# A change to a kernel

A Trainium2 kernel in raw Bass. Each change is traced through the code before it is run; then its result is given, and at the end why.

## The inputs

From the reference program:

~~~python
D_MODEL = 1024
BATCH = 1
SEQ = 256
DEPTH = 1
DEC_BATCH = 8
DEC_SEQ = 8
PAST_LEN = 2048
PAGE_SIZE = 128
MIX_WIDTH = D_MODEL
MOBA_HEADS = 8
MOBA_HEAD_DIM = 64
D_MOBA = MOBA_HEADS * MOBA_HEAD_DIM
MOBA_BLOCK = 256
MOBA_TOPK = 3
Q_BLOCK = 32
ROPE_THETA = 500000.0
ROPE_DIMS = MOBA_HEAD_DIM // 4
GLA_HEADS = 4
GLA_DK = 64
GLA_DV = 128
D_GLA_K = GLA_HEADS * GLA_DK
D_GLA = GLA_HEADS * GLA_DV
GLA_GATE_RANK = 16
GLA_GATE_NORM = 16.0
GLA_CHUNK = 64
D_FF = 2816
N_SUBLAYERS = 3
ALPHA = (2.0 * DEPTH) ** 0.25
BETA = (8.0 * DEPTH) ** -0.25
LN_EPS = 1e-5
RMS_EPS = 1e-6
MIX_COLS = (D_MOBA, D_MOBA, D_MOBA, D_GLA_K, D_GLA_K, D_GLA, D_GLA, GLA_GATE_RANK)
MIX_SPLITS = tuple(int(s) for s in np.cumsum(MIX_COLS)[:-1])
D_MIX_IN = int(sum(MIX_COLS))
kernel_name = 'hybrid_moba_gla_macaron_step'
_drawn_inputs = setup_inputs
def setup_inputs(seed: int = 0) -> dict:
    key = jax.random.key(seed)
    ks = jax.random.split(key, 21)
    n_pages = PAST_LEN // PAGE_SIZE
    n_phys = (DEC_BATCH * n_pages * 5) // 4
    def nrm(k, shape, scale):
        return jax.random.normal(k, shape, jnp.float32) * scale
    page_table = jax.random.permutation(ks[5], n_phys)[:DEC_BATCH * n_pages]
    page_table = page_table.reshape(DEC_BATCH, n_pages).astype(jnp.int32)
    return {
        'x_prompt': nrm(ks[0], (BATCH, SEQ, D_MODEL), 1.0),
        'x_sample': nrm(ks[1], (DEC_BATCH, DEC_SEQ, D_MODEL), 1.0),
        'cache_k': nrm(ks[2], (DEPTH, n_phys, PAGE_SIZE, MOBA_HEADS, MOBA_HEAD_DIM), 1.0),
        'cache_v': nrm(ks[3], (DEPTH, n_phys, PAGE_SIZE, MOBA_HEADS, MOBA_HEAD_DIM), 1.0),
        'state_gla': nrm(ks[4], (DEPTH, DEC_BATCH, GLA_HEADS, GLA_DK, GLA_DV), 1.0),
        'page_table': page_table,
        'c_prompt': nrm(ks[6], (BATCH, D_MODEL), 1.0),
        'c_sample': nrm(ks[7], (DEC_BATCH, D_MODEL), 1.0),
        'w_ada': nrm(ks[8], (DEPTH, D_MODEL, 3 * N_SUBLAYERS * D_MODEL), 0.5 * D_MODEL ** -0.5),
        'b_ada': nrm(ks[9], (DEPTH, 3 * N_SUBLAYERS * D_MODEL), 0.01),
        'ln_g': 1.0 + nrm(ks[10], (DEPTH, N_SUBLAYERS, D_MODEL), 0.01),
        'ln_b': nrm(ks[11], (DEPTH, N_SUBLAYERS, D_MODEL), 0.01),
        'w_ffn1_in': nrm(ks[12], (DEPTH, D_MODEL, 2 * D_FF), D_MODEL ** -0.5),
        'w_ffn1_out': nrm(ks[13], (DEPTH, D_FF, D_MODEL), BETA * D_FF ** -0.5),
        'w_mix_in': nrm(ks[14], (DEPTH, D_MODEL, D_MIX_IN), D_MODEL ** -0.5),
        'w_gk_up': nrm(ks[15], (DEPTH, GLA_GATE_RANK, D_GLA_K), GLA_GATE_RANK ** -0.5),
        'b_gk': nrm(ks[16], (DEPTH, D_GLA_K), 0.1),
        'gla_norm_g': 1.0 + nrm(ks[17], (DEPTH, GLA_DV), 0.01),
        'w_mix_out': nrm(ks[18], (DEPTH, MIX_WIDTH, D_MODEL), BETA * MIX_WIDTH ** -0.5),
        'w_ffn2_in': nrm(ks[19], (DEPTH, D_MODEL, 2 * D_FF), D_MODEL ** -0.5),
        'w_ffn2_out': nrm(ks[20], (DEPTH, D_FF, D_MODEL), BETA * D_FF ** -0.5),
    }
def setup_inputs(seed=0):
    import zlib
    import numpy as np
    out = dict(_drawn_inputs(seed))
    spreads = {}
    factors = {'ln_g': 3.106, 'gla_norm_g': 200.0, 'cache_v': 15.89, 'ln_b': 5.512, 'cache_k': 4.979}
    for name, (base, spread) in spreads.items():
        noise = np.random.default_rng([zlib.crc32(name.encode()), seed]).standard_normal(out[name].shape)
        drawn = base * np.exp(spread * noise) if base else spread * noise
        out[name] = __import__('jax').numpy.asarray(drawn.astype(out[name].dtype))
    for name, factor in factors.items():
        out[name] = (out[name] * factor).astype(out[name].dtype)
    return out
~~~

## The kernel

This version passes the check below. Parts that the changes do not touch are left out, as marked.

~~~python
from contextlib import ExitStack
import numpy as np
import concourse.bass as bass
from concourse import mybir
F32 = mybir.dt.float32
F32R = mybir.dt.float32r
I32 = mybir.dt.int32
ALU = mybir.AluOpType
ACT = mybir.ActivationFunctionType
X_AXIS = mybir.AxisListType.X
P = 128
D = 1024
KT = D // P
S = 256
NB, T = 8, 8
NS = NB * T
N = S + NS
TILES = [(0, P), (P, P), (S, NS)]
FF = 2816
FC = FF // P
# ... lines 21 to 23 left out
GP = GH // 2
# ... lines 25 to 33 left out
NC = 1 + NB
# ... lines 35 to 41 left out
GROUPS = RING // 4
QR = H * T
CQ, CK, CV, CQG, CKG, CVG, CGG = 0, 4, 8, 12, 14, 16, 20
NCH = 24
SLOT = 2048
R = 4
A1, F1, O1, A2, MI, MO, F2, O2, END = 0, 8, 52, 68, 74, 86, 90, 112, 128
MI_TILES = [0, 1, 2, 3, 6, 7, 4, 5, 8, 9, 10, 11]
# ... lines 50 to 61 stand in the diff
PAIR_AT = [0, 2, 1, 3] + list(range(4, 18))
ADA_PAIRS = len(PAIR_AT)
def ada_bank(pair):
    return 6 if pair == ADA_PAIRS - 1 else 4 + pair % 2
WSLOTS = [n for n in range(END) if not is_ada(n)]
WPOS = {n: i for i, n in enumerate(WSLOTS)}
PARTS = [0 if is_ada(n) else 1 for n in range(END)]
# ... lines 69 to 74 left out
def parts_before(n):
    return sum(PARTS[:n])
# ... lines 77 to 141 left out
FILLS += [("pick", NPAIR - 1)]
GROUP_AT = {key: n for n, key in enumerate(PAGE_GROUPS)}
FILL_AT = {key: n for n, key in enumerate(FILLS)}
IN_RING, IN_H, IN_M, IN_W = range(GROUPS), GROUPS, GROUPS + 1, GROUPS + 2
# ... lines 146 to 152 stand in the diff
        queue = [b for b in queue if n <= LAST_IN.get(b, n)]
        b = queue.pop(0)
        queue.append(b)
        buf.append(b)
        before.append(last.get(b))
        last[b] = n
    return buf, before, last
BUF, GROUP_BEFORE, LAST_GROUP = place_groups()
# ... lines 161 to 163 left out
def on_act(key):
# ... lines 165 to 175 left out
    return key[0] in ("rg", "nk", "nv", "nvg", "pt", "kd", "sp")
def act_through(n):
    return sum(1 for key in FILLS[:n + 1] if on_act(key))
# ... lines 179 to 182 left out
def shape_constants():
# ... lines 184 to 232 left out
    at, out = {}, []
    w = 0
    for name, a in parts.items():
        at[name] = (w, w + a.shape[1])
# ... lines 237 to 248 left out
def layer_kernel(nc, a, o):
    ctx = ExitStack()
    with ctx:
        def sb(name, shape, dt=F32, where=ctx):
            return where.enter_context(nc.sbuf_tensor(name, shape, dt))
        def sem(name):
            return ctx.enter_context(nc.semaphore(name))
# ... lines 256 to 259 left out
        with ExitStack() as weights:
            raw = sb("raw", [P, R, SLOT], F32, weights)
            wh = sb("wh", [P, 2, SLOT], F32R, weights)
            wl = sb("wl", [P, 2, SLOT], F32R, weights)
        ring = sb("ring", [P, RING, 512])
        kT = sb("kT", [P, 2, HP, 512])
        prob = sb("prob", [P, PAST])
        PT = sb("PT", [P, NPAGE, P])
        X = sb("X", [P, KT, N])
        Z = sb("Z", [P, KT, N])
# ... lines 270 to 275 stand in the diff
        cpk = sb("cpk", [P, KT, 32])
        arow = sb("arow", [P, 2, 256])
        affine = sb("affine", [P, KT, NC])
        prmT = sb("prmT", [P, NPRM])
# ... lines 280 to 297 left out
        with ExitStack() as ffn:
            Gh = sb("Gh", [P, FC, N], F32R, ffn)
            Gl = sb("Gl", [P, FC, N], F32R, ffn)
        with ExitStack() as ends:
# ... lines 302 to 305 left out
            scaled = sb("scaled", [P, KT, N], F32, ends)
            sq = sb("sq", [P, 4, 2, N], F32, ends)
        with ExitStack() as rows:
            sb("below_rows", [P, 2 * FC * N], F32, rows)
# ... lines 310 to 315 left out
        B = [ctx.enter_context(nc.psum_tensor(f"B{i}", [P, 512], F32)) for i in range(8)]
        OB = 2
        low_mo = Gh[:, :, :].rearrange("p c n -> p (c n)")[:, SLOT:2 * SLOT]
        def split_view(t, n, kind):
            v = t[:, wbuf(n), :]
            if n == MO + 1 and t is wl:
                v = low_mo
            if kind == "ffn_in":
                return v.rearrange("p (a k f) -> p a k f", a=2, k=KT)
            if kind == "wide":
                return v.rearrange("p (k f) -> p k f", k=KT)
            if kind == "ffn_out":
                return v[:, 0:11 * P].rearrange("p (k f) -> p k f", k=11)
            raise ValueError(kind)
# ... lines 330 to 337 stand in the diff
                half = (pages_h, pages_l)[j // 2][:, HP:KT, :].rearrange("p c n -> p (c n)")
                return half[:, 512 * (j % 2):512 * (j % 2) + 512]
            if b == IN_M:
                return M[:, :, :].rearrange("p c n -> p (c n)")[:, 512 * j:512 * j + 512]
# ... lines 342 to 360 left out
        Zf = Z[:, :, :].rearrange("p k n -> p (k n)")
# ... lines 362 to 376 left out
        mneg, ssum, rinv = small[:, 43:44], small[:, 44:45], small[:, 45:46]
        wins, ties = [small[:, 64 + 64 * x:128 + 64 * x].rearrange("p (n m) -> p n m", n=NBLK) for x in range(2)]
        own_mask = C("own").rearrange("p (i s) -> p i s", i=NPAIR)
        tie_mask = C("tie").rearrange("p (n m) -> p n m", n=NBLK)
# ... lines 381 to 386 stand in the diff
        s_c, s_prm, s_x, s_cst = sem("c_landed"), sem("prm_landed"), sem("x_landed"), sem("cst_landed")
        s_early = sem("early_cst_landed")
        s_gla, s_pg = sem("gla_landed"), sem("pages_landed")
        act_step, dve_step, pool_step = sem("act_step"), sem("dve_step"), sem("pool_step")
        c_sig, c_silu, c_T, c_ready, c_zero = sem("c_sig"), sem("c_silu"), sem("c_T"), sem("c_ready"), sem("c_zero")
        prm_T, x_T, x_copied = sem("prm_T"), sem("x_T"), sem("x_copied")
        out_read = sem("out_read")
        ada_row, ada_comb, ada_sum = sem("ada_row"), sem("ada_comb"), sem("ada_sum")
        hs_ready, h_ready, hh_ready, hl_ready = sem("hs_ready"), sem("h_ready"), sem("hh_ready"), sem("hl_ready")
        hs_scaled, hs_mult = sem("hs_scaled"), sem("hs_mult")
        sig_ready, g_ready = sem("sig_ready"), sem("g_ready")
        z_ready, zsum_ready = sem("z_ready"), sem("zsum_ready")
        mean_ready, d_ready, sq_ready, sq_used = sem("mean_ready"), sem("d_ready"), sem("sq_ready"), sem("sq_used")
        std_ready = sem("std_ready")
        rg_hi, rg_lo, mi_sig = sem("rg_hi"), sem("rg_lo"), sem("mi_sig")
        roped, mod_ready = sem("roped"), sem("mod_ready")
        new_ready = sem("new_ready")
        ps_max, ps_exp, ps_norm, po_hi = sem("ps_max"), sem("ps_exp"), sem("ps_norm"), sem("po_hi")
        g_abs, g_ln, g_D, g_e, g_qk = sem("g_abs"), sem("g_ln"), sem("g_D"), sem("g_e"), sem("g_qk")
        g_eb, kd_diff, g_kd, kd_ready, att_ready = (sem("g_eb"), sem("kd_diff"), sem("g_kd"), sem("kd_ready"),
                                                    sem("att_ready"))
        go_sq, go_r, go_o, go_hi, go_done = sem("go_sq"), sem("go_r"), sem("go_o"), sem("go_hi"), sem("go_done")
        rows_zero, s_rows = sem("rows_zero"), sem("affine_rows_landed")
        z_turned, moments, y_root, y_rstd = sem("z_turned"), sem("moments"), sem("y_root"), sem("y_rstd")
        y_normed, y_scaled = sem("y_normed"), sem("y_scaled")
        sp_half, km_ready = sem("sp_half"), sem("km_ready")
        q_zero, q_ready, pad_zero = sem("q_zero"), sem("q_ready"), sem("pad_zero")
        tp_filled, tp_act, tp_dve = sem("tp_filled"), sem("tp_act"), sem("tp_dve")
        s_out, own_ready, bias_ready, exp_done = sem("s_out"), sem("own_ready"), sem("bias_ready"), sem("exp_done")
        rinv_ready, v_used, pv_out, om_ready = sem("rinv_ready"), sem("v_used"), sem("pv_out"), sem("om_ready")
        late_copied, mo_whole, mo_half = sem("late_copied"), sem("mo_whole"), sem("mo_half")
        sq_sum = sem("sq_sum")
        o_hi, s_act, s_dve = sem("o_hi"), sem("s_act"), sem("s_dve")
        y_pool, y_dve, y_stored, stored = sem("y_pool"), sem("y_dve"), sem("y_stored"), sem("stored")
# ... lines 421 to 428 left out
        class Steps:
            def __init__(self, eng, s):
                self.eng, self.s, self.base, self.k = eng, s, 0, 0
            def __call__(self, ins):
                ins.then_inc(self.s, 1)
                self.k += 1
                self.eng.wait_ge(self.s, self.base + self.k)
        class At:
            def __init__(self, n0=0, i=0, step=0):
                self.n0, self.i = n0 + i * step, None
            def __call__(self, f, off=0):
                return f(self.n0 + off)
        def split_through(n):
            return parts_before(n + 1)
        block = ctx.enter_context(nc.Block())
        @block.sync
        def _(sp):
            ada = a["w_ada"].rearrange("(k p) f -> p k f", p=P)
            ffn_in = [a[w].rearrange("(k p) (h f) -> p k h f", p=P, h=2) for w in ("w_ffn1_in", "w_ffn2_in")]
# ... lines 448 to 450 left out
            def wait_used(n):
                kind, i, g, bi = PAGE_GROUPS[n]
                if kind == "k":
                    sp.wait_ge(tp_filled, FILL_AT[("k", i, g, bi, 3)] + 1)
                else:
# ... lines 456 to 467 stand in the diff
                        sp.wait_ge(used, before + 1)
                    else:
                        sp.wait_ge(lo_ready, split_through(before))
            def load_wide(t, src, c):
                c = c if isinstance(c, int) else sp.snap(c)
                dst = raw_view(t.n0).rearrange("p (k f) -> p k f", k=KT)
                wait_free(t)
                for ks in (slice(0, 4), slice(4, 8)):
                    sp.dma_start(dst[:, ks, :], src[:, ks, bass.ds(c, 256)]).then_inc(landing(t.n0), 16)
            def load_ada(n):
                turn, half = divmod(ADA_AT[n], 2)
                pair = PAIR_AT[turn]
                dst = raw_view(n).rearrange("p (k f) -> p k f", k=4)
                wait_free(At(n))
                for x in range(2):
                    sp.dma_start(dst[:, 2 * x:2 * x + 2, :],
                                 ada[:, 4 * half + 2 * x:4 * half + 2 * x + 2, 512 * pair:512 * pair + 512]
                                 ).then_inc(landing(n), 16)
            def load_ffn_in(t, src, c):
                c = c if isinstance(c, int) else sp.snap(c)
                dst = raw_view(t.n0).rearrange("p (a k f) -> p a k f", a=2, k=KT)
                wait_free(t)
                for h in range(2):
                    sp.dma_start(dst[:, h, :, :], src[:, :, h, bass.ds(c, P)]).then_inc(landing(t.n0), 16)
            def load_ffn_out(t, src, half, c):
                c = c if isinstance(c, int) else sp.snap(c)
                dst = raw[:, t.n0 % R, 0:11 * P].rearrange("p (k f) -> p k f", k=11)
                wait_free(t)
                for lo, hi in ((0, 6), (6, 11)):
                    sp.dma_start(dst[:, lo:hi, :], src[:, 11 * half + lo:11 * half + hi, bass.ds(c, P)]
                                 ).then_inc(landing(t.n0), 16)
            def load_pages(n):
                kind, i, g, bi = PAGE_GROUPS[n]
                cache = a["cache_k"] if kind == "k" else a["cache_v"]
# ... lines 502 to 508 left out
                elif b == IN_H:
                    sp.wait_ge(used, MI + 12)
                elif b == IN_M:
                    sp.wait_ge(tp_filled, FILL_AT[("po", 3)] + 1)
                elif b == IN_W:
# ... lines 514 to 520 stand in the diff
            for k in range(4):
                load_ada(A1 + k)
            for name, rows in PRM_ROWS:
                sp.dma_start(prow[PRM_AT[name]:PRM_AT[name] + rows, :],
                             a[name].rearrange("(r p) -> r p", p=P)).then_inc(s_prm, 16)
            sp.dma_start(xn[:, 0:2, :], a["x_prompt"].rearrange("(t p) d -> p t d", p=P)).then_inc(s_x, 16)
            sp.dma_start(xn[0:NS, 2, :], a["x_sample"]).then_inc(s_x, 16)
            load_ada(A1 + 4)
            load_ffn_in(At(F1), ffn_in[0], 0)
            for k in range(5, 8):
                load_ada(A1 + k)
            for i in range(11):
                for j in range(2):
                    if i + j:
                        load_ffn_in(At(F1 + 2 * j, i, 4), ffn_in[0], i * 256 + P * j)
                    load_ada(F1 + 4 * i + 2 * j + 1)
                if i == 1:
                    sp.dma_start(cst[:, EARLY:], a["ctab"][:, EARLY:]).then_inc(s_cst, 16)
                    sp.dma_start(wrg[:, :, :], a["w_mix_in"][:, MIX - RANK:MIX].rearrange("(k p) f -> p k f", p=P)
                                 ).then_inc(s_gla, 16)
                    sp.dma_start(wgk[:, :], a["w_gk_up"]).then_inc(s_gla, 16)
                    sp.dma_start(pages[:, :], a["page_table"]).then_inc(s_pg, 16)
# ... lines 543 to 549 stand in the diff
            sp.wait_ge(s_pg, 16)
            for n in range(len(PAGE_GROUPS)):
                for k in range(2):
                    if n == len(PAGE_GROUPS) - 8 + 3 * k:
                        load_wide(At(MO + k), mix_out, 256 * k)
                load_pages(n)
            for k in range(2, 4):
                load_wide(At(MO + k), mix_out, 256 * k)
            for k in range(2):
                load_ffn_in(At(F2 + k), ffn_in[1], P * k)
            sp.wait_ge(stored, 16 * STORED_MIX)
            for dst, src in ((g_rows, a["ln_g"]), (b_rows, a["ln_b"])):
                sp.dma_start(dst[:, :], src[2 * D:3 * D].rearrange("(o d) -> o d", o=1).broadcast_to([P, D])
                             ).then_inc(s_rows, 16)
            for i in range(5):
                for j in range(4):
                    load_ffn_in(At(F2 + 2 + j, i, 4), ffn_in[1], i * 512 + P * (2 + j))
# ... lines 567 to 569 left out
            for n, (half, t) in enumerate(Y_GROUPS):
                t0, tn = TILES[t]
                if n in Y_ON_POOL:
                    sp.wait_ge(y_pool, y_rows(n, True))
                else:
                    sp.wait_ge(y_dve, y_rows(n, False))
                fs = slice(512 * half, 512 * half + 512)
                dst = o["y_prompt"][t0:t0 + tn, fs] if t < 2 else o["y_sample"][:, fs]
                sp.dma_start(dst, xn[0:tn, t, fs]).then_inc(y_stored, 16)
            sp.wait_ge(stored, 16 * STORED_MIX)
            sp.wait_ge(y_stored, 16 * len(Y_GROUPS))
        @block.tensor
        def _(pe):
            ident = C("ident")
            def wait_high(t):
                pe.wait_ge(hi_ready, t(split_through))
            def wait_low(t):
                pe.wait_ge(lo_ready, t(split_through))
            def product(out, t, high, low, xh, xl, start, stop, low_waited):
                last = len(high) - 1
# ... lines 590 to 597 left out
            def input_piece(s, k):
                pe.wait_ge(hh_ready, rounded(s, k))
                pe.wait_ge(hl_ready, rounded(s, k))
            def high_piece(t, kind, b0, k):
                vh = split_view(wh, t.n0, kind)
                for h in range(2):
                    w = vh[:, h, k, :] if kind == "ffn_in" else vh[:, k, h * P:(h + 1) * P]
                    pe.matmul(B[b0 + h][:, 0:N], w, Hh[:, k, :], start=(k == 0), stop=False)
                    pe.matmul(B[b0 + h][:, 0:N], w, Hl[:, k, :], start=False, stop=False)
            def low_pieces(t, kind, b0):
                vl = split_view(wl, t.n0, kind)
# ... lines 609 to 613 left out
                m.then_inc(used, 1)
            def pair_slot(t, kind, b0):
                vh, vl = split_view(wh, t.n0, kind), split_view(wl, t.n0, kind)
                wait_high(t)
                xh, xl = [Hh[:, k, :] for k in range(KT)], [Hl[:, k, :] for k in range(KT)]
                for h in range(2):
                    if kind == "ffn_in":
                        high, low = [vh[:, h, k, :] for k in range(KT)], [vl[:, h, k, :] for k in range(KT)]
                    else:
                        fs = slice(h * P, (h + 1) * P)
                        high, low = [vh[:, k, fs] for k in range(KT)], [vl[:, k, fs] for k in range(KT)]
# ... lines 625 to 627 left out
                m.then_inc(used, 1)
            def early_slot(k):
                t = At(MO + k)
                vh, vl = split_view(wh, t.n0, "wide"), split_view(wl, t.n0, "wide")
# ... lines 632 to 643 left out
            def late_slot(k):
                t = At(MO + k)
                vh, vl = split_view(wh, t.n0, "wide"), split_view(wl, t.n0, "wide")
# ... lines 647 to 651 left out
                m.then_inc(used, 1)
# ... lines 653 to 658 left out
            def hidden_slot(t, half, bank):
                vh, vl = split_view(wh, t.n0, "ffn_out"), split_view(wl, t.n0, "ffn_out")
                wait_high(t)
                ks = range(11 * half, 11 * half + 11)
                product(B[bank][:, 0:N], t, [vh[:, k, :] for k in range(11)], [vl[:, k, :] for k in range(11)],
                        [Gh[:, k, :] for k in ks], [Gl[:, k, :] for k in ks],
                        half == 0, half == 1, False).then_inc(used, 1)
            def ada_slot(n):
                pair, half = divmod(ADA_AT[n], 2)
                v = raw_view(n).rearrange("p (k f) -> p k f", k=4)
                if half == 0 and 2 <= pair < ADA_PAIRS - 1:
                    pe.wait_ge(ada_sum, pair - 1)
                pe.wait_ge(landing(n), landed_need(n))
                for k in range(4):
                    m = pe.matmul(B[ada_bank(pair)][32 * k:32 * k + 32, :], cpk[:, 4 * half + k, :], v[:, k, :],
                                  start=(half == 0), stop=(half == 1))
                m.then_inc(used, 1)
            def ada_turn(pair):
                pe.wait_ge(ada_row, pair + 1)
                for h in range(4):
# ... lines 679 to 689 stand in the diff
                    pe.matmul(bank[:, :], ident, cst[:, 0:512], start=True, stop=True)
            def norm_mean(s):
                if s == 0:
                    pe.wait_ge(s_cst, 16)
                pe.wait_ge(zsum_ready, s + 1)
                pe.matmul(MEAN, C("mean"), zsum[:, :], start=True, stop=False)
                pe.wait_ge(z_ready, KT * s + KT - 1)
                pe.matmul(MEAN, C("mean"), Z[:, KT - 2, :], start=False, stop=False)
                pe.wait_ge(z_ready, KT * s + KT)
                pe.matmul(MEAN, C("mean"), Z[:, KT - 1, :], start=False, stop=True).then_inc(mean_ready, 1)
            def norm_var(s):
                for j in range(4):
                    if j < 2:
                        pe.wait_ge(sq_ready, 4 * s + j + 1)
                    else:
                        pe.wait_ge(sq_sum, 2 * s + j - 1)
                    for k in range(2 if j < 2 else 1):
                        m = pe.matmul(VAR, C("mean"), sq[:, j, k, :], start=(j == 0 and k == 0), stop=(j == 3))
                    m.then_inc(sq_used, 1)
# ... lines 709 to 714 left out
                m.then_inc(x_T, 1)
            pe.wait_ge(s_early, 16)
            pe.wait_ge(c_silu, 1)
            for k in range(KT):
# ... lines 719 to 763 stand in the diff
                    pe.wait_ge(out_read, i * 2 + (READ["F1"] + j - 1))
                    if i + j == 0:
                        continue
                    pair_slot(At(F1 + 4 * i + 2 * j), "ffn_in", 2 * j)
# ... lines 768 to 785 stand in the diff
                if m is not None:
                    if on_act(FILLS[m]):
                        pe.wait_ge(tp_act, act_through(m))
                    else:
# ... lines 790 to 799 left out
            def turn_keys(i, j, bi):
                at = wait_pages(("k", i, j, bi))
                for p in range(4):
                    bank = turn_bank(("k", i, j, bi, p))
                    for c in range(HP):
                        m = pe.transpose(bank[:, c * P:(c + 1) * P], at[p][:, c * P:(c + 1) * P], ident)
# ... lines 806 to 823 left out
            def turn_probs(i):
                for q in range(5):
                    bank = turn_bank(("p", i, q))
                    pe.wait_ge(exp_done, 9 * i + min(2 * q + 2, 9))
                    if q < 4:
                        for p in range(4):
                            at = (4 * q + p) * P
# ... lines 831 to 834 left out
            def values(i, bi, g):
                out = B[OB][:, bi * P:(bi + 1) * P]
                at = wait_pages(("v", i, g, bi))
# ... lines 838 to 884 left out
            def level(lv):
# ... lines 886 to 888 left out
                for t in tiles:
                    t0 = TILES[t][0]
                    i0 = t0 if lv < 5 else P
                    for h in range(GH):
                        rows = slice(GK * (h % 2), GK * (h % 2) + GK)
                        at = 256 * t + h // 2 * P
# ... lines 895 to 1002 left out
            def rotate(c):
                pe.wait_ge(out_read, READ["MI"] + c // 2 + 1)
# ... lines 1005 to 1012 left out
            def gap(n):
# ... lines 1014 to 1025 left out
                if n == 8:
                    pe.wait_ge(out_read, READ["MI"] + 8)
                    turn_back("nv", CV)
                if n == 10:
                    pe.wait_ge(out_read, READ["MI"] + 10)
# ... lines 1031 to 1033 left out
            for n in range(1, 12):
                pe.wait_ge(out_read, READ["MI"] + n - 1)
                pair_slot(At(MI + n), "wide", 2 * (n % 2))
                gap(n)
            pe.wait_ge(out_read, READ["MI"] + 12)
# ... lines 1039 to 1115 left out
            late_slot(0)
            late_slot(1)
            turn_late(0)
            turn_late(1)
# ... lines 1120 to 1126 stand in the diff
            wait_high(At(F2 + 1))
            for k in range(KT):
                input_piece(2, k)
                high_piece(At(F2), "ffn_in", 0, k)
                high_piece(At(F2 + 1), "ffn_in", 2, k)
            low_pieces(At(F2), "ffn_in", 0)
            low_pieces(At(F2 + 1), "ffn_in", 2)
            for i in range(5):
# ... lines 1135 to 1141 stand in the diff
                    bank = Y_BANKS[3 * (k // 4) + t]
                    m = pe.transpose(bank[0:tn, (k % 4) * P:(k % 4 + 1) * P], Z[:, k, t0:t0 + tn], ident)
                m.then_inc(z_turned, 1)
            for i in range(4):
# ... lines 1146 to 1151 stand in the diff
            keep_busy(B[0], 1)
            turn_sum(KT - 1)
        @block.scalar
        def _(act):
            step = Steps(act, act_step)
            def act_(out, in_, func=ACT.Copy, **kw):
                return act.activation(out, in_, func, **kw)
            def high(t):
                n = t.n0
                act.wait_ge(landing(n), landed_need(n))
# ... lines 1162 to 1178 stand in the diff
                for j in range(4):
                    act.wait_ge(d_ready, 4 * s + j + 1)
                    act_(sq[:, j, :, :], Z[:, 2 * j:2 * j + 2, :], ACT.Square).then_inc(sq_ready, 1)
            def norm_root(s):
                act.wait_ge(sq_used, 4 * s + 4)
                act_(rstd[:, :], VAR, ACT.Sqrt, bias=C("eps")).then_inc(std_ready, 1)
# ... lines 1185 to 1192 left out
            def ada_rows(pair, last):
                act.wait_ge(used, last + 1)
                if pair >= 1:
                    act.wait_ge(ada_comb, pair)
# ... lines 1197 to 1208 stand in the diff
            high(At(F1 + 2))
            for i in range(11):
                for j in range(2):
                    act.wait_ge(used, F1 + 4 * i + 2 * j + 1)
                    act.wait_ge(out_read, i * 2 + (READ["F1"] + j - 1))
                    act_(sg[:, j, :], B[2 * j][:, 0:N], ACT.Sigmoid).then_inc(sig_ready, 1)
                    high(At(F1 + 2 * j + 4 if 2 * i + j < 20 else O1 + j, i if 2 * i + j < 20 else 0, 4))
                ada_rows(4 + i, F1 + 4 * i + 3)
            act.wait_ge(s_gla, 32)
            act_(wrgh[:, :, :], wrg[:, :, :]).then_inc(rg_hi, 1)
            for i in range(4):
                for j in range(4 if i < 3 else 2):
                    high(At(O1 + j + 2, i, 4))
            ada_rows(15, A2 + 1)
            norm_squares(0)
            norm_root(0)
            high(At(MI))
            ada_rows(16, A2 + 3)
            round_input(1, 0, KT // 2)
            round_input(1, KT // 2, KT)
            high(At(MI + 1))
            ada_rows(17, A2 + 5)
            def wait_fill(key):
                act.wait_ge(tp_filled, FILL_AT[key] + 1)
            def keys_act(i, j, bi):
                for p in range(4):
                    key = ("k", i, j, bi, p)
                    if on_act(key):
# ... lines 1237 to 1239 left out
                        else:
                            act.wait_ge(used, MI + 12)
# ... lines 1242 to 1276 left out
            def prompt_high(c):
                wait_fill(("po", c))
                act_(Hh[:, c, 0:S], tb(("po", c))[:, 0:S]).then_inc(po_hi, 1)
# ... lines 1280 to 1284 left out
            def level_exps(lv):
# ... lines 1286 to 1289 left out
                if lv == 0:
                    act.wait_ge(act_step, step.base + step.k)
                act_(tD[:, :, 0:ns], tD[:, :, 0:ns], ACT.Exp, scale=-1 / 16).then_inc(g_e, 1)
            def mix(k):
# ... lines 1294 to 1316 left out
                if k == 15:
                    wait_fill(("sp",))
                    src = tb(("sp",)).rearrange("p (c h v) -> p c h v", c=GP, h=2)
                    act_(stp[0:GK, :, :], src[0:GK, :, 0, :]).then_inc(sp_half, 1)
                    act_(stp[GK:P, :, :], src[GK:P, :, 1, :]).then_inc(tp_act, 1)
# ... lines 1322 to 1325 left out
                if k == 18:
                    act.wait_ge(go_o, 1)
                    act.wait_ge(v_used, v_index(2, 0, 3) + 1)
                    act_(Hh[:, HP:KT, :].rearrange("p c n -> p (c n)"), gtmp).then_inc(go_hi, 1)
            def turned_back(name, dst):
                for t, (_, tn) in enumerate(TILES):
# ... lines 1332 to 1334 left out
                    act_(dst[0:tn, t, :], tb((name, t))[0:tn, :]).then_inc(tp_act, 1)
            for n in range(12):
                act.wait_ge(used, MI + n + 1)
# ... lines 1338 to 1349 left out
                if n == 1:
                    act.wait_ge(g_abs, 1)
                    step(act_(tK[:, :, :], tE[:, :, :], ACT.Exp, scale=-1.0))
                    act_(tQ[:, :, :], tK[:, :, :], ACT.Ln, bias=1.0).then_inc(g_ln, 1)
# ... lines 1354 to 1447 left out
            for k in range(2):
                act.wait_ge(used, F2 + k + 1)
                act_(sg[:, k, :], B[2 * k][:, 0:N], ACT.Sigmoid).then_inc(sig_ready, 1)
                high(At(F2 + k + 2))
            for i in range(5):
                for j in range(4):
                    act.wait_ge(used, At(F2 + 2 + j, i, 4)(lambda m: m + 1))
                    act.wait_ge(out_read, i * 4 + (READ["F2"] + j + 1))
# ... lines 1456 to 1464 left out
            act_(token_rstd[:, :], token_mv[:, :, 1], ACT.Sqrt, bias=C("eps")).then_inc(y_root, 1)
            act.wait_ge(y_rstd, 1)
            for n in Y_ON_POOL:
                half, t = Y_GROUPS[n]
                tn = TILES[t][1]
                act_(xn[0:tn, t, 512 * half:512 * (half + 1)], Y_BANKS[n][0:tn, :], ACT.Identity,
                     scale=token_rstd[0:tn, t:t + 1], bias=token_shift[0:tn, t:t + 1]).then_inc(y_normed, 1)
        @block.vector
        def _(dve):
# ... lines 1474 to 1476 left out
            def low(t):
                n = t.n0
                dve.wait_ge(hi_ready, t(split_through))
                if before_refill(n):
                    dve.wait_ge(used, before_refill(n))
                dst = low_mo if n == MO + 1 else wl[:, wbuf(n), :]
                dve.tensor_tensor(dst, raw_view(n), f32(wh[:, wbuf(n), :]), ALU.subtract
                                  ).then_inc(lo_ready, 1)
            def strip_sum(pair):
                dve.wait_ge(ada_comb, pair + 1)
                src = B[ada_bank(pair)][:, :].rearrange("p (h s c) -> p h c s", h=4, s=4)[:, :, 0:NC, :]
                at = 4 * PAIR_AT[pair]
                dve.tensor_reduce(mod[:, at:at + 4, :], src, X_AXIS, ALU.add).then_inc(ada_sum, 1)
# ... lines 1490 to 1509 left out
            def sample_scale(s, lo, hi):
                r = rstd[:, S:N].unsqueeze(1).broadcast_to([P, hi - lo, NS])
                dve.tensor_tensor(scaled[:, lo:hi, S:N], Z[:, lo:hi, S:N], r, ALU.mult).then_inc(hs_scaled, 1)
            def sample_mult(s, lo, hi):
                dst = scaled if s else Z
                src = (scaled if s else X)[:, lo:hi, S:N]
# ... lines 1516 to 1524 left out
            def sample_low(s, lo, hi):
                dve.wait_ge(hs_ready, 2 * s + 1 + (1 if lo else 0))
                dve.wait_ge(hh_ready, rounded(s, lo) - 1)
                dve.tensor_tensor(Hl[:, lo:hi, S:N], (scaled if s else Z)[:, lo:hi, S:N], f32(Hh[:, lo:hi, S:N]),
                                  ALU.subtract).then_inc(hl_ready, 1)
            def prompt(s, k):
# ... lines 1531 to 1536 left out
                m.then_inc(h_ready, 1)
            def rest(s, k):
                dve.wait_ge(h_ready, KT * s + k + 1)
                dve.wait_ge(hh_ready, rounded(s, k))
# ... lines 1541 to 1621 left out
            def hidden(k, j, read):
                step(dve.tensor_tensor(hf[:, j, :], sg[:, j, :], B[2 * j][:, 0:N], ALU.mult))
                dve.tensor_tensor(hf[:, j, :], hf[:, j, :], B[2 * j + 1][:, 0:N], ALU.mult).then_inc(out_read, 1)
                dve.wait_ge(out_read, read)
# ... lines 1626 to 1630 left out
                dve.tensor_tensor(gl, hf[:, j, :], f32(gh), ALU.subtract).then_inc(g_ready, 1)
# ... lines 1632 to 1667 left out
            for i in range(4):
                for j in range(4):
                    if j % 2:
                        dve.wait_ge(used, At(O1 + j, i, 4)(lambda m: m + 1))
# ... lines 1672 to 1699 left out
            def block_values(i, j):
                dve.wait_ge(s_out, 2 * (4 * i + j) + 2)
                src = B[j % 2][:, :].rearrange("p (n k) -> p n k", n=2)
                dve.tensor_reduce(gate[:, 2 * j:2 * j + 2], src, X_AXIS, ALU.add).then_inc(dve_step, 1)
                step.k += 1
                dve.tensor_reduce(bmax[:, 2 * j:2 * j + 2], src, X_AXIS, ALU.max).then_inc(s_dve, 1)
            def own(i):
                n = FILL_AT[("own", i)]
                wait_fill(("own", i))
                dst = prob_own[:, 0:NS]
                dve.tensor_tensor(dst, tb(("own", i))[:, 0:NS], own_mask[:, i, :], ALU.add).then_inc(tp_dve, 1)
                dve.wait_ge(tp_dve, dve_through(n))
                dve.tensor_reduce(bmax[:, NBLK:NBLK + 1], dst, X_AXIS, ALU.max).then_inc(own_ready, 1)
            def choose(i):
                dve.wait_ge(dve_step, step.base + step.k)
# ... lines 1715 to 1736 left out
            def probs_dve(i, q):
# ... lines 1738 to 1740 left out
                if q < 4:
                    dst, src = PT[:, 4 * q:4 * q + 4, :], tb(("p", i, q)).rearrange("p (k s) -> p k s", k=4)
                else:
                    dst, src = PT_own, tb(("p", i, q))[:, 0:P]
                dve.tensor_copy(dst, src).then_inc(tp_dve, 1)
# ... lines 1746 to 1752 left out
            def out_low(i):
                dve.wait_ge(o_hi, i + 1)
                ts = slice(S + 2 * T * i, S + 2 * T * (i + 1))
                dve.tensor_tensor(Hl[:, 0:HP, ts], tb(("pick", i))[:, 0:HP * 2 * T].rearrange("p (c s) -> p c s", c=HP),
                                  f32(Hh[:, 0:HP, ts]), ALU.subtract).then_inc(tp_dve, 1)
# ... lines 1758 to 1797 left out
            def level_qk(lv):
# ... lines 1799 to 1805 left out
                dve.wait_ge(dve_step, step.base + step.k)
            def level_masks(lv):
                mk = gmask[:, lv, :].unsqueeze(1).unsqueeze(1).broadcast_to([P, 2, GP, P])
                dst = att[:, 0:2, :, :]
                for odd in range(2):
                    n = FILL_AT[("ga", lv, odd)]
                    wait_fill(("ga", lv, odd))
                    src = tb(("ga", lv, odd)).rearrange("p (t h i) -> p t h i", t=2, h=GP)
                    to = (masked if lv else dst).rearrange("p t (h two) i -> p two t h i", two=2)[:, odd]
                    dve.tensor_tensor(to, src, mk, ALU.mult).then_inc(tp_dve, 1)
                    dve.wait_ge(tp_dve, dve_through(n))
                if lv == 0:
                    mk = gmask[0:NS, 0, 0:NS].unsqueeze(1).broadcast_to([NS, GP, NS])
                    for odd in range(2):
                        wait_fill(("ga2", odd))
                        src = tb(("ga2", odd))[0:NS, 0:2 * P].rearrange("p (h i) -> p h i", h=GP)[:, :, 0:NS]
                        to = att[0:NS, 2, :, 0:NS].rearrange("p (h two) i -> p two h i", two=2)[:, odd]
                        dve.tensor_tensor(to, src, mk, ALU.mult).then_inc(tp_dve, 1)
                    dve.wait_ge(tp_dve, dve_through(FILL_AT[("ga2", 1)]))
                    dve.sem_inc(att_ready, 1)
                else:
                    dve.tensor_tensor(dst, dst, masked, ALU.add).then_inc(att_ready, 1)
# ... lines 1828 to 1845 left out
            def state_new(b):
                wait_fill(("ss", b))
                src = tb(("ss", b)).rearrange("p (c h v) -> p c h v", c=GP, h=2)
# ... lines 1849 to 1924 left out
            for n in range(12):
# ... lines 1926 to 1934 left out
                else:
                    for h in range(2):
# ... lines 1937 to 1939 left out
                        if h:
                            m.then_inc(out_read, 1)
                            dve.wait_ge(out_read, READ["MI"] + n + 1)
# ... lines 1943 to 1950 left out
                if n == 5:
                    dve.wait_ge(out_read, READ["MI"] + 6)
# ... lines 1953 to 2026 left out
            for k in range(2):
                dve.wait_ge(used, MO + k + 1)
                dve.tensor_copy(arow[0:NS, k, :], late_out(k)).then_inc(late_copied, 1)
            low(At(MO + 2))
            for k in range(4):
                if k < 2:
                    dve.wait_ge(mo_whole, k + 1)
                elif k == 2:
                    dve.wait_ge(used, MO + k + 1)
# ... lines 2036 to 2038 left out
                if k == 3:
                    dve.wait_ge(used, MO + k + 1)
# ... lines 2041 to 2048 left out
            for k in range(2):
                dve.wait_ge(sig_ready, FC + k + 1)
# ... lines 2051 to 2184 left out
~~~

## The check

Each version is built for the chip and then run in the instruction-level simulator with its race detector on. The run must end, and the outputs must be finite and agree with the reference within bounds. A version can fail by a data race, a semaphore race, a deadlock, NaN or inf, wrong values, a read of memory that it has not written, or a refusal by the build. The simulator fills memory that was never written with NaN and refuses most reads of bytes that still belong to an earlier tile. The race detector takes semaphore waits and drains, with what follows from them, as order. Queue order serves between TensorE's matmuls and transposes, except in the row-tile case below; on another engine it does not order a compute instruction's write after an earlier compute instruction's read, whatever the distance. It also counts as data races, when nothing orders them, two engines on one PSUM bank and 32-partition quadrant, reads included; two matmuls from different row tiles of one tiling mode into one bank and quadrant; and two Pool instructions in which different Q7 cores both read or both write the same 16 partitions, the cores being counted from each operand's start partition. A wait on an engine's compute instruction covers its earlier compute instructions. Most reads of SBUF or PSUM bytes last written under another tensor's name are refused, padding included.

## Change 1, to the kernel above

~~~diff
--- before.py
+++ after.py
@@ -50,12 +50,15 @@
 EARLY_SLOT = (2, 1)
 MO_BANKS = [0, 3, 5, 0]
 READ = {"F1": 1, "O1": 23, "MI": 31, "MO": 43, "F2": 47, "O2": 69}
-RING_ORDER = list(range(A1, A1 + 5)) + [F1] + list(range(A1 + 5, A1 + 8)) + list(range(F1 + 1, END))
+RING_ORDER = (list(range(A1, A1 + 5)) + [F1] + list(range(A1 + 5, A1 + 8)) + list(range(F1 + 1, A2))
+              + list(range(A2 + 2, END)))
 RING_AT = {n: at for at, n in enumerate(RING_ORDER)}
 def landed_need(n):
-    if MO <= n < MO + 2:
+    if own_place(n):
         return 32
-    return 32 * sum(1 for m in range(RING_AT[n] % R, RING_AT[n] + 1, R) if not MO <= m < MO + 2)
+    return 32 * sum(1 for at in range(RING_AT[n] % R, RING_AT[n] + 1, R) if not own_place(RING_ORDER[at]))
+def own_place(n):
+    return A2 <= n < A2 + 2 or MO <= n < MO + 2
 def is_ada(n):
     return n < F1 or (F1 <= n < O1 and (n - F1) % 2 == 1) or A2 <= n < MI
 ADA_AT = {n: m for m, n in enumerate([n for n in range(END) if is_ada(n)])}
@@ -146,7 +149,7 @@
 BEGIN_AT = {GROUP_AT[("v", 1, 1, 0)]: IN_M, GROUP_AT[("v", 2, 0, 0)]: IN_W}
 LAST_IN = {IN_H: GROUP_AT[("v", 2, 3, 0)], IN_M: GROUP_AT[("k", 3, 3, 1)], IN_W: GROUP_AT[("v", 3, 0, 0)]}
 def place_groups():
-    queue, last, buf, before = [(MI + x) % R for x in range(R)] + [IN_H], {}, [], []
+    queue, last, buf, before = [(RING_AT[MI] + x) % R for x in range(R)] + [IN_H], {}, [], []
     for n in range(len(PAGE_GROUPS)):
         if n in BEGIN_AT:
             queue.insert(0, BEGIN_AT[n])
@@ -270,6 +273,8 @@
         with ExitStack() as inputs:
             pages_h = sb("pages_h", [P, KT, N], F32, inputs)
             pages_l = sb("pages_l", [P, KT, N], F32, inputs)
+        in_hh = pages_h[:, :, :].rearrange("p c n -> p (c n)")[:, 0:SLOT]
+        in_hl = pages_l[:, :, :].rearrange("p c n -> p (c n)")[:, 0:SLOT]
         Hh = sb("Hh", [P, KT, N], F32R)
         Hl = sb("Hl", [P, KT, N], F32R)
         mod = sb("mod", [P, NM * KT, NC])
@@ -330,8 +335,12 @@
         def raw_view(n):
             if n == MO:
                 return M[:, :, :].rearrange("p c n -> p (c n)")[:, 0:SLOT]
+            if A2 <= n < A2 + 2:
+                return (in_hh, in_hl)[n - A2][:, :]
             return W[:, 0:SLOT] if n == MO + 1 else raw[:, RING_AT[n] % R, :]
         def landing(n):
+            if A2 <= n < A2 + 2:
+                return landed_a2[n - A2]
             return landed_mo[n - MO] if MO <= n < MO + 2 else landed[RING_AT[n] % R]
         def page_at(b, j):
             if b == IN_H:
@@ -381,6 +390,7 @@
         gmask = C("gmask").rearrange("p (l i) -> p l i", l=5)
         landed = [sem(f"landed_{i}") for i in range(R)]
         landed_mo = [sem(f"landed_mo_{i}") for i in range(2)]
+        landed_a2 = [sem(f"landed_a2_{i}") for i in range(2)]
         page_landed = [sem(f"page_landed_{i}") for i in range(GROUPS + 3)]
         hi_ready, lo_ready = sem("hi_ready"), sem("lo_ready")
         used = sem("used")
@@ -456,12 +466,14 @@
                     sp.wait_ge(v_used, v_index(i, bi, g) + 1)
             def wait_free(t):
                 n = t.n0
-                if n == MO:
+                if A2 <= n < A2 + 2:
+                    sp.wait_ge(used, F1 + 43)
+                elif n == MO:
                     wait_used(LAST_GROUP[IN_M])
                 elif n == MO + 1:
                     wait_used(LAST_GROUP[IN_W])
                 elif MO + 2 <= n < F2 + 2:
-                    wait_used(LAST_GROUP[n % R])
+                    wait_used(LAST_GROUP[RING_AT[n] % R])
                 elif n >= R:
                     before = RING_ORDER[RING_AT[n] - R]
                     if is_ada(before):
@@ -514,7 +526,7 @@
                     sp.wait_ge(stored, 4 * 16)
                     sp.wait_ge(tp_filled, FILL_AT[("go", 3)] + 1)
                 else:
-                    sp.wait_ge(lo_ready, split_through(MI + 8 + (b - MI) % R))
+                    sp.wait_ge(lo_ready, split_through(MI + 8 + (b - RING_AT[MI]) % R))
                 for j in range(4):
                     sp.dma_start(page_at(b, j), cache[bass.ds(page[j], 1), :, :].rearrange("o s f -> s (o f)")
                                  ).then_inc(page_landed[b], 16)
@@ -543,7 +555,10 @@
             for i in range(4):
                 for j in range(4):
                     load_ffn_out(At(O1 + j, i, 4), ffn_out[0], j % 2, i * 256 + P * (j // 2))
-            for k in range(6):
+                if i == 1:
+                    load_ada(A2)
+                    load_ada(A2 + 1)
+            for k in range(2, 6):
                 load_ada(A2 + k)
             for n in range(12):
                 load_wide(At(MI + n), mix_in, 256 * MI_TILES[n])
@@ -679,11 +694,15 @@
                     m = pe.transpose(B[ada_bank(pair)][:, h * P:(h + 1) * P],
                                      arow[:, h // 2, h % 2 * P:(h % 2 + 1) * P], ident)
                 m.then_inc(ada_comb, 1)
-            def hidden_out(base, read):
+            def hidden_out(base, read, hidden_before, between):
+                pe.wait_ge(g_ready, hidden_before + 11)
                 for i in range(4):
                     for j in range(4):
                         if j % 2 == 0:
                             pe.wait_ge(out_read, i * 2 + (read + j // 2 - 1))
+                        if i == 0 and j == 1:
+                            between()
+                            pe.wait_ge(g_ready, hidden_before + FC)
                         hidden_slot(At(base + j, i, 4), j % 2, j // 2)
             def keep_busy(bank, n):
                 for _ in range(n):
@@ -719,45 +738,46 @@
                 m = pe.transpose(B[0][:, NC * k:NC * (k + 1)], crow[:, k * P:(k + 1) * P], ident[0:NC, 0:NC])
             m.then_inc(c_T, 1)
             pe.wait_ge(c_ready, 1)
-            def first_half(lo, hi):
-                t = At(F1)
+            def first_high(lo, hi):
                 for k in range(lo, hi):
                     input_piece(0, k)
-                    high_piece(t, "ffn_in", 0, k)
-                if lo == 0:
-                    wait_low(t)
-                vl = split_view(wl, t.n0, "ffn_in")
+                    high_piece(At(F1), "ffn_in", 0, k)
+            def first_low(lo, hi):
+                vl = split_view(wl, F1, "ffn_in")
                 for h in range(2):
                     for k in range(lo, hi):
                         m = pe.matmul(B[h][:, 0:N], vl[:, h, k, :], Hh[:, k, :], start=False, stop=(k == KT - 1))
-                if hi == KT:
-                    m.then_inc(used, 1)
+                return m
             for k in range(4):
                 ada_slot(A1 + k)
                 if k == 2:
                     ada_turn(0)
-            keep_busy(B[0], 2)
+            keep_busy(B[0], 1)
             pe.wait_ge(s_prm, 16 * len(PRM_ROWS))
             pe.transpose(B[1][:, 0:NPRM], prow[:, :], ident[0:NPRM, 0:NPRM]).then_inc(prm_T, 1)
+            ada_turn(1)
+            keep_busy(B[0], 1)
             pe.wait_ge(s_x, 32)
             for k in range(4):
                 x_tile(k)
-            ada_turn(1)
             ada_slot(A1 + 4)
             for k in range(4, KT):
                 x_tile(k)
             pe.wait_ge(out_read, 1)
+            keep_busy(B[0], 2)
             wait_high(At(F1))
-            keep_busy(B[0], 1)
-            first_half(0, KT // 2)
+            first_high(0, KT // 2)
             ada_slot(A1 + 5)
+            ada_slot(A1 + 6)
             ada_turn(2)
-            ada_slot(A1 + 6)
+            wait_low(At(F1))
+            first_low(0, KT // 2)
+            ada_slot(A1 + 7)
             keep_busy(B[3], 1)
-            ada_slot(A1 + 7)
             ada_turn(3)
             keep_busy(B[3], 2)
-            first_half(KT // 2, KT)
+            first_high(KT // 2, KT)
+            first_low(KT // 2, KT).then_inc(used, 1)
             ada_slot(F1 + 1)
             for i in range(11):
                 for j in range(2):
@@ -768,18 +788,18 @@
                     ada_slot(F1 + 4 * i + 2 * j + 1)
                     if i >= 1 and j == 0:
                         ada_turn(3 + i)
-            ada_turn(14)
-            pe.wait_ge(g_ready, FC)
-            hidden_out(O1, READ["O1"])
-            for k in range(6):
-                ada_slot(A2 + k)
-                if k == 1:
-                    norm_mean(0)
-                if k == 2:
-                    norm_var(0)
-                if k in (2, 4):
-                    ada_turn(15 + k // 2 - 1)
-            keep_busy(B[2], 1)
+            hidden_out(O1, READ["O1"], 0, lambda: ada_turn(14))
+            ada_slot(A2)
+            ada_slot(A2 + 1)
+            norm_mean(0)
+            ada_slot(A2 + 2)
+            norm_var(0)
+            ada_turn(15)
+            ada_slot(A2 + 3)
+            ada_slot(A2 + 4)
+            ada_slot(A2 + 5)
+            ada_turn(16)
+            keep_busy(B[2], 2)
             pe.wait_ge(out_read, READ["MI"])
             def turn_bank(key):
                 n, m = FILL_AT[key], BEFORE[FILL_AT[key]]
@@ -1120,7 +1140,9 @@
             pair_slot(At(MO + 2), "wide", MO_BANKS[2])
             pe.wait_ge(out_read, READ["MO"] + 1)
             pair_slot(At(MO + 3), "wide", MO_BANKS[3])
+            keep_busy(B[2], 1)
             norm_mean(1)
+            keep_busy(B[2], 2)
             norm_var(1)
             keep_busy(B[2], 6)
             pe.wait_ge(out_read, READ["F2"])
@@ -1135,7 +1157,6 @@
                 for j in range(4):
                     pe.wait_ge(out_read, i * 4 + (READ["F2"] + j + 1))
                     pair_slot(At(F2 + 2 + j, i, 4), "ffn_in", 2 * (j % 2))
-            pe.wait_ge(g_ready, 2 * FC)
             def turn_sum(k):
                 pe.wait_ge(z_ready, 2 * KT + k + 1)
                 for t, (t0, tn) in enumerate(TILES):
@@ -1146,6 +1167,8 @@
                 for j in range(4):
                     if j % 2 == 0:
                         pe.wait_ge(out_read, i * 2 + (READ["O2"] + j // 2 - 1))
+                    if i == 0 and j == 1:
+                        pe.wait_ge(g_ready, 2 * FC)
                     hidden_slot(At(O2 + j, i, 4), j % 2, j // 2)
                     if j % 2 == 0 and 2 * i + j // 2 >= 1:
                         turn_sum(2 * i + j // 2 - 1)
@@ -1162,17 +1185,21 @@
                 if before_refill(n):
                     act.wait_ge(used, before_refill(n))
                 act_(wh[:, wbuf(n), :], raw_view(n)).then_inc(hi_ready, 1)
-            def round_input(s, lo=0, hi=KT):
+            def round_sample(s, lo, hi):
                 src = scaled if s else Z
                 act.wait_ge(hs_ready, 2 * s + 1 + (1 if lo else 0))
                 act_(Hh[:, lo:hi, S:N], src[:, lo:hi, S:N]).then_inc(hh_ready, 1)
+            def round_prompt(s, k):
+                act.wait_ge(h_ready, KT * s + k + 1)
+                if s:
+                    act_(Hh[:, k, 0:S], scaled[:, k, 0:S], ACT.Identity, bias=mod[:, 3 * s * KT + k, 0:1]
+                         ).then_inc(hh_ready, 1)
+                else:
+                    act_(Hh[:, k, 0:S], Z[:, k, 0:S]).then_inc(hh_ready, 1)
+            def round_input(s, lo, hi):
+                round_sample(s, lo, hi)
                 for k in range(lo, hi):
-                    act.wait_ge(h_ready, KT * s + k + 1)
-                    if s:
-                        act_(Hh[:, k, 0:S], src[:, k, 0:S], ACT.Identity, bias=mod[:, 3 * s * KT + k, 0:1]
-                             ).then_inc(hh_ready, 1)
-                    else:
-                        act_(Hh[:, k, 0:S], src[:, k, 0:S]).then_inc(hh_ready, 1)
+                    round_prompt(s, k)
             def norm_squares(s):
                 act_(root_probe[:, :], C("eps"), ACT.Sqrt).then_inc(act_step, 1)
                 step.k += 1
@@ -1197,12 +1224,19 @@
                 act_(arow[:, :, :].rearrange("p a f -> p (a f)"), B[ada_bank(pair)][:, :]).then_inc(ada_row, 1)
             ada_rows(0, A1 + 1)
             ada_rows(1, A1 + 3)
-            for k in range(KT):
-                if k == 6:
-                    round_input(0, 0, KT // 2)
-                    high(At(F1))
+            def x_copy(k):
                 act.wait_ge(x_T, k + 1)
                 act_(X[:, k, :], B[X_BANKS[k % 4]][:, 0:N]).then_inc(x_copied, 1)
+            for k in range(4):
+                x_copy(k)
+            round_sample(0, 0, KT // 2)
+            round_prompt(0, 0)
+            round_prompt(0, 1)
+            high(At(F1))
+            round_prompt(0, 2)
+            round_prompt(0, 3)
+            for k in range(4, KT):
+                x_copy(k)
             ada_rows(2, A1 + 5)
             ada_rows(3, A1 + 7)
             round_input(0, KT // 2, KT)
~~~

### Trace

1. Hunks in order.
   - RING_ORDER drops A2 and A2+1. `landed_need` uses `own_place`.
   - The page queue starts at `RING_AT[MI] % R`.
   - `in_hh`/`in_hl` are added as views of `pages_h`/`pages_l`.
   - `raw_view` and `landing` get A2 cases, with new semaphores `landed_a2`.
   - `wait_free` gets an A2 case, and its MO+2..F2+1 case indexes `LAST_GROUP[RING_AT[n] % R]`.
   - `load_pages` re-bases the MI slot it waits for.
   - sync loads A2 and A2+1 inside the O1 loop.
   - `hidden_out` waits `g_ready` in two parts and runs `ada_turn(14)` between them.
   - The PE prologue is reordered (B[0], B[1], B[3], banks 4 and 5). The A2 slots and turns are reordered.
   - `keep_busy` is added around the second norm. The `2 * FC` wait moves to the second O2 slot.
   - ACT splits `round_input` and moves the x copies and `high(F1)`.

2. Ring numbers. RING_ORDER has 126 entries. A1..A1+4 sit at 0..4, F1 at 5, A1+5..7 at 6..8, F1+1 = 9 at 9. So RING_AT[n] = n for 9 <= n < 68. From A2+2 = 70 on, RING_AT[n] = n - 2: MI = 74 at 72, MO+2 = 88 at 86, F2 = 90 at 88, O2 = 112 at 110. From 70 on, slot `RING_AT[n] % 4` therefore differs from `n % 4` by two. Is every use of `n % R` converted?
   - `raw_view`: `raw[:, RING_AT[n] % R, :]`, yes.
   - `landing`: `landed[RING_AT[n] % R]`, yes.
   - `wait_free` for MO+2..F2+1: 86, 87, 88, 89 give slots 2, 3, 0, 1, yes.
   - `load_pages`: slot b waits for MI+8+b, at 80+b, slot b, yes.
   - `load_ada`, `load_wide` and `load_ffn_in` write `raw_view(...)`, yes.
   - `load_ffn_out`: `dst = raw[:, t.n0 % R, 0:11 * P]`. No hunk touches it.

3. `load_ffn_out` on O1: n = 52..67, where RING_AT[n] = n, so `t.n0 % R` is still right. On O2, n = 112..127. The sync lines 567 to 569 are left out, but they stand between the F2 loads and the output stores. The consumer `hidden_slot(At(O2 + j, i, 4), ...)` needs 1408-element ffn_out tiles, and `load_ffn_out` is the loader of that form; it takes `src` and serves O1. With n = 112 it writes slot 112 % 4 = 0. `high` reads `raw_view(112)`, slot 110 % 4 = 2, after waiting on `landing(112)` = landed[2]. The tile lands in one slot and is read from another.

4. Does anything order that misplaced write against slot 0's owner? Slot 0 holds n with RING_AT = 108, that is n = 110, the next to last F2 load (F2+20), fetched by `load_ffn_in` over all 2048 elements.
   - `wait_free(112)`: n is outside the special ranges, so `before = RING_ORDER[110 - 4]` = 108, and sync waits `lo_ready` to `split_through(108)`.
   - Tile 110 is converted later: ACT `act_(wh..., raw_view(110))` and DVE `tensor_tensor(dst, raw_view(110), ...)` come after those of 108. Their `lo_ready` is split_through(110), two above what sync has seen.
   - DMA 112 thus writes `raw[:, 0, 0:1408]` with nothing ordering it after the ACT and DVE reads of tile 110. DMA 110 itself was issued after a wait for 106 only, and the sync queue gives no completion order: the Trainium skill's DMA page says two DMAs of one queue may finish their writes out of order, and only the completion semaphore orders them. Sync waits on no landing of 110. That is a write against a write as well as a write against two reads.

5. Middle and last trips. n = 114 goes to slot 2 after `lo_ready` of 110, while ACT and DVE take tile 112 from slot 2, again unordered. n = 127 goes to slot 3 while its reader uses 125 % 4 = 1. Even without a race report, tile 112 would be formed from the bytes of F2 tile 108 or of a misplaced tile, so y would be wrong but finite. The fault recurs in every O2 tile.

6. The A2 buffers. `pages_h` has 8 x 320 = 2560 elements per partition, and SLOT is 2048, so the view fits. The `inputs` stack closes before `Hh` and `Hl` are allocated, so they appear to alias. `wait_free` for A2 waits `used` 51, which covers slots 0..50; F1+42 = 50 is the last `pair_slot` reading Hh and Hl. The next writers, `round_input(1, ...)` for `Hh` and DVE's `sample_low(1, ...)` and `rest(1, k)` for `Hl`, wait on norm results that depend on `norm_mean(0)`, issued after `ada_slot(A2 + 1)`. Slots wait on `landed_a2` at 32, two DMAs of 16. This closes.

7. RING_AT has no entry for 68 and 69, but the printed uses branch before indexing. A2+2 at 68 refills RING_ORDER[64] = 64, O1+12; MI at 72 refills A2+2, an ada slot. Both are consistent.

8. `hidden_out`: slot O1 uses Gh chunks 0..10 and waits `g_ready` 11; slot O1+1 waits 22. The second pass drops its initial `g_ready` wait. Its first slot waits `out_read` 0 + 69 + 0 - 1 = 68, which is 47 + 21. `hidden` increments `out_read` for one chunk after earlier chunks' `gl` writes on DVE, and a wait covers that engine's earlier instructions, so chunks 0..10 are covered as far as printed. Lines 1626 to 1630 are left out.

9. PE prologue. `ada_slot(A1 + 6)` (pair 3, bank 5) waits `ada_sum` 2, from `strip_sum(1)`, whose `ada_turn(1)` now comes earlier. `ada_turn(2)` needs ACT `ada_rows(2)`, gated by `used` 6 and the x copies; each x tile was issued before. `first_high` starts at k = 0 only, and `first_low(4, 8)` stops at k = 7 and increments `used` once, to 9 = F1+1. ACT's `hh_ready` order is kept: sample, then prompts 0..3. No cycle appears here, although DVE's `x_copied` waits are in left-out lines.

10. `keep_busy(B[0], 2)` and `first_high` now run while ACT may still copy x tiles 4..7. X_BANKS is left out, so whether one of these is B[0] or B[1] cannot be decided. If it were, that too would be a data race.

11. Weighing. The unconverted `t.n0 % R` in `load_ffn_out` is the certain fault. It sends O2 tile 112 onto slot 0, still owed to ACT's and DVE's reads of tile 110, with sync ordered only behind 108. The race detector judges by waits, so it should report before outputs are compared; wrong values would follow otherwise. The forecast is a data race on `raw`.

Verdict before the run: it fails with a data race (chance of passing: 4 in 100).

### Result

The version failed with a data race.

~~~text
RaceCondition: Single-core race (core 0)
WRITE(raw) without proper synchronization with prior op WRITE(raw) that updates landed_0 to 848, but this WRITE only waited on landed_0 >= 832. Both are SDMA packets (numbered per (queue, engine) ring, over the whole run, in the order their producers registered them): prior is packets on HWDGE queue of SP (qSPDynamicHW) engines 0,1,2,3,4,5,6,7,8,9,10,11,12,13,14,15 (#489 on engine 0); current is packets on HWDGE queue of SP (qSPDynamicHW) engines 0,1,2,3,4,5,6,7,8,9,10,11,12,13,14,15 (#493 on engine 0): same ring (engine 0), but no packet from #489 up to (not including) #493 carries DMB or WB, [cut]
Prior Instruction I-2315 :  SP DMACopy wait:S[lo_ready]>=71 out=[dt.float32@raw_set:[[8192, 128], [128, 8], [1, 128]]] in=[dt.float32@in_w_ffn2_in_set+2560:[[5632, 128], [720896, 8], [1, 128]]] queue=qSPDynamicHW mode=Copy oob_is_err=True cce_op=AluOpType.bypass single_packet=False ant_dge_precooked=True  update:S[landed_0]+=16
Current Instruction I-2321 :  SP DMACopy wait:S[lo_ready]>=73 out=[dt.float32@raw_set:[[8192, 128], [128, 6], [1, 128]]] in=[dt.float32@in_w_ffn2_out_set:[[1024, 128], [131072, 6], [1, 128]]] queue=qSPDynamicHW mode=Copy oob_is_err=True cce_op=AluOpType.bypass single_packet=False ant_dge_precooked=True  update:S[landed_2]+=16
~~~

## Trying a fix

Steps 2 to 4 found it: I-2315 is the F2+20 load into slot 0 (landed_0 to 848), I-2321 the O2 load, which increments landed_2 yet writes slot 112 % 4 = 0. The destination must follow RING_AT, as `landing` and `raw_view` do. The message's tail is cut.

~~~diff
--- before.py
+++ after.py
@@ -504,5 +504,5 @@
             def load_ffn_out(t, src, half, c):
                 c = c if isinstance(c, int) else sp.snap(c)
-                dst = raw[:, t.n0 % R, 0:11 * P].rearrange("p (k f) -> p k f", k=11)
+                dst = raw_view(t.n0)[:, 0:11 * P].rearrange("p (k f) -> p k f", k=11)
                 wait_free(t)
                 for lo, hi in ((0, 6), (6, 11)):
~~~

For O1 the slot stays n % 4; for O2 it becomes (n - 2) % 4, the slot whose previous reader `wait_free` awaits and whose landing `high` awaits. No memory or semaphore count changes. The risk is a second fault hidden so far: the bank of the x copies against `keep_busy(B[0], 2)`, the aliases `in_hh` and `in_hl`, or a left-out line that still takes n % R. The first fault stopped the run late, which speaks for the earlier parts. Chance of passing: 80 in 100.

The patched version passed the check.

The run confirms the patch for the check; the patched version was not run on a chip. It cures the fault: each O2 tile now lands in the slot that its wait frees and its readers use. No order is added, and nothing of the change is given up. The code shows no other printed destination that still takes `% R` of the tile number. No number in the try needs correcting.

## Why change 1 failed

The deciding rule is on the Trainium skill's DMA page: the queue does not order the writes of two DMAs, and what a kernel author has to order them is a wait on the first one's completion semaphore. The message adds that no packet between the two carries a barrier. In the code, a tile's destination must be the slot that its wait frees. The earlier kernel was protected because `RING_AT[n]` equalled n from F1+1 on. A chip would be harmed whatever the timing: the readers would take a tile from a slot where it was never loaded.

The trace in hindsight. The forecast before the run was right. Steps 2 to 4 decided it, and step 4 also named the write against write pair that the message reports. Step 3 inferred the O2 call from left-out lines, and I-2321, reading `w_ffn2_out`, confirms it. Steps 8 and 9 rested partly on left-out DVE lines, and step 10 left the banks of the x copies open. The patched version keeps that order and passes, so for the check the doubts of steps 8 to 10 are settled; on a chip they were not run.

To carry over. When entries leave a buffer ring and its positions stop matching the tile number, check every loader's destination as well as its view, wait and landing semaphore for a leftover `n % R`, and work one late tile through all four.
